# A fourth score buffer for stick-breaking attention, overlaid on the norm scratch, with the value products of two heads interleaved

A Trainium2 kernel in raw Bass, reviewed for correctness before it was run.

## The reference

~~~python
import jax, jax.numpy as jnp
from jax import lax
import numpy as np
D_MODEL = 1024
BATCH = 1
SEQ = 512
DEPTH = 1
N_MEM = 256
D_MIX = D_MODEL
POOL_WIDTH = D_MIX // 2
POOL_WINDOWS = (2, 4, 8, 16)
POOL_GROUPS = len(POOL_WINDOWS)
POOL_GROUP_DIM = POOL_WIDTH // POOL_GROUPS
SGU_WIDTH = D_MIX - POOL_WIDTH
SGU_HEADS = 4
SGU_HEAD_DIM = SGU_WIDTH // SGU_HEADS
CHUNK = 128
D_IN_PROJ = POOL_WIDTH + 2 * SGU_WIDTH
XATTN_HEADS = 4
XATTN_HEAD_DIM = D_MODEL // XATTN_HEADS
D_FF = 2816
CONV_WIDTH = 3
EPS = 1e-6
def rmsnorm(x, g):
    xf = x.astype(jnp.float32)
    y = xf * lax.rsqrt(jnp.mean(xf * xf, axis=-1, keepdims=True) + EPS)
    return (y * g.astype(jnp.float32)).astype(x.dtype)
def layernorm_nobias(x, g):
    xf = x.astype(jnp.float32)
    mu = jnp.mean(xf, axis=-1, keepdims=True)
    xc = xf - mu
    y = xc * lax.rsqrt(jnp.mean(xc * xc, axis=-1, keepdims=True) + EPS)
    return (y * g.astype(jnp.float32)).astype(x.dtype)
def pool_mixer(p, pool_w, pool_scale):
    B, S, _ = p.shape
    pf = p.astype(jnp.float32)
    c = jnp.pad(jnp.cumsum(pf, axis=1), ((0, 0), (1, 0), (0, 0)))
    t = jnp.arange(S)
    diffs = []
    for gi, win in enumerate(POOL_WINDOWS):
        sl = slice(gi * POOL_GROUP_DIM, (gi + 1) * POOL_GROUP_DIM)
        cg = c[..., sl]
        prev = jnp.pad(cg, ((0, 0), (win - 1, 0), (0, 0)))[:, :S]
        count = jnp.minimum(t + 1, win).astype(jnp.float32)[None, :, None]
        diffs.append((cg[:, 1:] - prev) / count - pf[..., sl])
    d = jnp.stack(diffs, axis=2).astype(p.dtype)
    y = jnp.einsum('bsgc,gcd->bsgd', d, pool_w).reshape(B, S, POOL_WIDTH)
    return y * pool_scale
def sgu_mixer(u, v, sgu_g, sgu_w, sgu_b):
    B, S, _ = u.shape
    vn = layernorm_nobias(v, sgu_g)
    vc = vn.reshape(B, S // CHUNK, CHUNK, SGU_HEADS, SGU_HEAD_DIM)
    mask = jnp.tril(jnp.ones((CHUNK, CHUNK), dtype=bool))
    w_masked = jnp.where(mask[None], sgu_w, jnp.zeros_like(sgu_w))
    z = jnp.einsum('hts,bnshd->bnthd', w_masked, vc) + sgu_b.T[:, :, None]
    return u * z.reshape(B, S, SGU_WIDTH)
def mem_cross_attention(xn, mem, mem_g, wq, wk, wv, wo):
    B, S, _ = xn.shape
    memn = rmsnorm(mem, mem_g)
    q = (xn @ wq).reshape(B, S, XATTN_HEADS, XATTN_HEAD_DIM)
    k = (memn @ wk).reshape(B, N_MEM, XATTN_HEADS, XATTN_HEAD_DIM)
    v = (memn @ wv).reshape(B, N_MEM, XATTN_HEADS, XATTN_HEAD_DIM)
    s = jnp.einsum('bshd,bmhd->bhsm', q, k).astype(jnp.float32) * (XATTN_HEAD_DIM ** -0.5)
    pr = jax.nn.softmax(s, axis=-1).astype(v.dtype)
    o = jnp.einsum('bhsm,bmhd->bshd', pr, v).reshape(B, S, D_MODEL)
    return o @ wo
def conv_ffn(xn, w_up, conv_w, conv_b, w_down):
    S = xn.shape[1]
    h = xn @ w_up
    hp = jnp.pad(h, ((0, 0), (CONV_WIDTH - 1, 0), (0, 0)))
    hc = conv_b + sum(conv_w[k] * hp[:, k:k + S] for k in range(CONV_WIDTH))
    gate, val = jnp.split(hc, 2, axis=-1)
    return (jax.nn.silu(gate) * val) @ w_down
def first_inputs(seed: int = 0) -> dict:
    key = jax.random.key(seed)
    ks = jax.random.split(key, 24)
    f32 = jnp.float32
    n = lambda k, shape, s: (jax.random.normal(k, shape, f32) * s)
    gain = lambda k, shape: 1.0 + 0.05 * jax.random.normal(k, shape, f32)
    L = DEPTH
    return {
        "x": jax.random.normal(ks[0], (BATCH, SEQ, D_MODEL), f32),
        "mem": jax.random.normal(ks[1], (BATCH, N_MEM, D_MODEL), f32),
        "norm_mix_g": gain(ks[2], (L, D_MODEL)),
        "w_in": n(ks[3], (L, D_MODEL, D_IN_PROJ), D_MODEL ** -0.5),
        "pool_w": n(ks[4], (L, POOL_GROUPS, POOL_GROUP_DIM, POOL_GROUP_DIM), POOL_GROUP_DIM ** -0.5),
        "pool_scale": 1.0 + 0.1 * jax.random.normal(ks[5], (L, POOL_WIDTH), f32),
        "sgu_g": gain(ks[6], (L, SGU_WIDTH)),
        "sgu_w": n(ks[7], (L, SGU_HEADS, CHUNK, CHUNK), CHUNK ** -0.5),
        "sgu_b": 1.0 + 0.05 * jax.random.normal(ks[8], (L, SGU_HEADS, CHUNK), f32),
        "w_out": n(ks[9], (L, D_MIX, D_MODEL), D_MIX ** -0.5),
        "norm_xattn_g": gain(ks[10], (L, D_MODEL)),
        "mem_norm_g": gain(ks[11], (L, D_MODEL)),
        "wq": n(ks[12], (L, D_MODEL, D_MODEL), D_MODEL ** -0.5),
        "wk": n(ks[13], (L, D_MODEL, D_MODEL), D_MODEL ** -0.5),
        "wv": n(ks[14], (L, D_MODEL, D_MODEL), D_MODEL ** -0.5),
        "wo": n(ks[15], (L, D_MODEL, D_MODEL), D_MODEL ** -0.5),
        "norm_ffn_g": gain(ks[16], (L, D_MODEL)),
        "w_up": n(ks[17], (L, D_MODEL, 2 * D_FF), D_MODEL ** -0.5),
        "conv_w": n(ks[18], (L, CONV_WIDTH, 2 * D_FF), CONV_WIDTH ** -0.5),
        "conv_b": n(ks[19], (L, 2 * D_FF), 0.02),
        "w_down": n(ks[20], (L, D_FF, D_MODEL), D_FF ** -0.5),
        "final_norm_g": gain(ks[21], (D_MODEL,)),
    }
def first_block(x, mem, norm_mix_g, w_in, pool_w, pool_scale, sgu_g, sgu_w, sgu_b, w_out,
              norm_xattn_g, mem_norm_g, wq, wk, wv, wo,
              norm_ffn_g, w_up, conv_w, conv_b, w_down, final_norm_g):
    h = x
    for l in range(DEPTH):
        xn = rmsnorm(h, norm_mix_g[l])
        proj = xn @ w_in[l]
        p = proj[..., :POOL_WIDTH]
        uv = jax.nn.gelu(proj[..., POOL_WIDTH:], approximate=False)
        u, v = uv[..., :SGU_WIDTH], uv[..., SGU_WIDTH:]
        y_pool = pool_mixer(p, pool_w[l], pool_scale[l])
        y_sgu = sgu_mixer(u, v, sgu_g[l], sgu_w[l], sgu_b[l])
        h = h + jnp.concatenate([y_pool, y_sgu], axis=-1) @ w_out[l]
        xn = rmsnorm(h, norm_xattn_g[l])
        h = h + mem_cross_attention(xn, mem, mem_norm_g[l], wq[l], wk[l], wv[l], wo[l])
        xn = rmsnorm(h, norm_ffn_g[l])
        h = h + conv_ffn(xn, w_up[l], conv_w[l], conv_b[l], w_down[l])
    return rmsnorm(h, final_norm_g)
ATTN_HEADS = 8
HEAD_DIM = 64
ATTN_WIDTH = ATTN_HEADS * HEAD_DIM
CONV_WIDTH_2 = D_MODEL - ATTN_WIDTH
CONV_KERNEL = 31
FFN_KERNEL = 3
BLOCK_Q = 128
IN_WIDTH = 3 * ATTN_WIDTH + 2 * CONV_WIDTH_2
def rms_norm(x, g):
    xf = x.astype(jnp.float32)
    y = xf * lax.rsqrt(jnp.mean(xf * xf, axis=-1, keepdims=True) + EPS)
    return (y * g.astype(jnp.float32)).astype(x.dtype)
def layer_norm(x, g, b):
    xf = x.astype(jnp.float32)
    mu = jnp.mean(xf, axis=-1, keepdims=True)
    xc = xf - mu
    var = jnp.mean(xc * xc, axis=-1, keepdims=True)
    y = xc * lax.rsqrt(var + EPS) * g.astype(jnp.float32) + b.astype(jnp.float32)
    return y.astype(x.dtype)
def causal_depthwise_conv(x, w, b):
    k_width, channels = w.shape
    y = lax.conv_general_dilated(
        x, w[:, None, :].astype(x.dtype),
        window_strides=(1,), padding=[(k_width - 1, 0)],
        dimension_numbers=("NWC", "WIO", "NWC"),
        feature_group_count=channels)
    return y + b.astype(x.dtype)
def stick_breaking_attention(q, k, v):
    seq = q.shape[1]
    scale = q.shape[-1] ** -0.5
    outs = []
    for start in range(0, seq, BLOCK_Q):
        end = min(start + BLOCK_Q, seq)
        qb = q[:, start:end].astype(jnp.float32)
        kb = k[:, :end].astype(jnp.float32)
        vb = v[:, :end].astype(jnp.float32)
        z = jnp.einsum("bqhd,bkhd->bhqk", qb, kb) * scale
        t_idx = start + jnp.arange(end - start)[:, None]
        s_idx = jnp.arange(end)[None, :]
        mask = s_idx < t_idx
        log_beta = jax.nn.log_sigmoid(z)
        log_one_minus = jnp.where(mask, jax.nn.log_sigmoid(-z), 0.0)
        tail = lax.cumsum(log_one_minus, axis=3, reverse=True) - log_one_minus
        weights = jnp.where(mask, jnp.exp(log_beta + tail), 0.0)
        outs.append(jnp.einsum("bhqk,bkhd->bqhd", weights, vb))
    return jnp.concatenate(outs, axis=1).astype(v.dtype)
def second_inputs(seed: int = 0) -> dict:
    key = jax.random.key(seed)
    ks = jax.random.split(key, 16)
    f32 = jnp.float32
    out_scale = (2.0 * DEPTH) ** -0.5
    def nrm(k, shape, s):
        return jax.random.normal(k, shape, f32) * s
    return {
        "x": jax.random.normal(ks[0], (BATCH, SEQ, D_MODEL), f32),
        "norm1_g": 1.0 + nrm(ks[1], (DEPTH, D_MODEL), 0.02),
        "w_in": nrm(ks[2], (DEPTH, D_MODEL, IN_WIDTH), D_MODEL ** -0.5),
        "q_norm_g": 1.0 + nrm(ks[3], (DEPTH, HEAD_DIM), 0.02),
        "k_norm_g": 1.0 + nrm(ks[4], (DEPTH, HEAD_DIM), 0.02),
        "conv_dw_w": nrm(ks[5], (DEPTH, CONV_KERNEL, CONV_WIDTH_2), CONV_KERNEL ** -0.5),
        "conv_dw_b": nrm(ks[6], (DEPTH, CONV_WIDTH_2), 0.01),
        "conv_ln_g": 1.0 + nrm(ks[7], (DEPTH, CONV_WIDTH_2), 0.02),
        "conv_ln_b": nrm(ks[8], (DEPTH, CONV_WIDTH_2), 0.01),
        "w_out": nrm(ks[9], (DEPTH, D_MODEL, D_MODEL), D_MODEL ** -0.5 * out_scale),
        "norm2_g": 1.0 + nrm(ks[10], (DEPTH, D_MODEL), 0.02),
        "w_up": nrm(ks[11], (DEPTH, D_MODEL, 2 * D_FF), D_MODEL ** -0.5),
        "ffn_dw_w": nrm(ks[12], (DEPTH, FFN_KERNEL, D_FF), FFN_KERNEL ** -0.5),
        "ffn_dw_b": nrm(ks[13], (DEPTH, D_FF), 0.01),
        "w_down": nrm(ks[14], (DEPTH, D_FF, D_MODEL), D_FF ** -0.5 * out_scale),
    }
def second_block(x, norm1_g, w_in, q_norm_g, k_norm_g, conv_dw_w, conv_dw_b,
              conv_ln_g, conv_ln_b, w_out, norm2_g, w_up, ffn_dw_w, ffn_dw_b,
              w_down):
    bsz, seq, _ = x.shape
    splits = [ATTN_WIDTH, 2 * ATTN_WIDTH, 3 * ATTN_WIDTH, 3 * ATTN_WIDTH + CONV_WIDTH_2]
    for layer in range(DEPTH):
        h = rms_norm(x, norm1_g[layer])
        proj = h @ w_in[layer]
        q, k, v, glu_a, glu_b = jnp.split(proj, splits, axis=-1)
        q = rms_norm(q.reshape(bsz, seq, ATTN_HEADS, HEAD_DIM), q_norm_g[layer])
        k = rms_norm(k.reshape(bsz, seq, ATTN_HEADS, HEAD_DIM), k_norm_g[layer])
        v = v.reshape(bsz, seq, ATTN_HEADS, HEAD_DIM)
        attn = stick_breaking_attention(q, k, v).reshape(bsz, seq, ATTN_WIDTH)
        c = glu_a * jax.nn.sigmoid(glu_b)
        c = causal_depthwise_conv(c, conv_dw_w[layer], conv_dw_b[layer])
        c = jax.nn.silu(layer_norm(c, conv_ln_g[layer], conv_ln_b[layer]))
        mixed = jnp.concatenate([attn, c], axis=-1) @ w_out[layer]
        x = x + mixed
        h = rms_norm(x, norm2_g[layer])
        gate, val = jnp.split(h @ w_up[layer], 2, axis=-1)
        gate = jax.nn.silu(causal_depthwise_conv(gate, ffn_dw_w[layer], ffn_dw_b[layer]))
        x = x + (gate * val) @ w_down[layer]
    return x
def setup_inputs(seed=0):
    out = dict(first_inputs(seed))
    for name, value in second_inputs(seed + 1).items():
        if name != "x":
            out[name + "_2"] = value
    return out
def reference(
    x, mem, norm_mix_g, w_in, pool_w, pool_scale, sgu_g, sgu_w, sgu_b, w_out, norm_xattn_g,
    mem_norm_g, wq, wk, wv, wo, norm_ffn_g, w_up, conv_w, conv_b, w_down, final_norm_g,
    norm1_g_2, w_in_2, q_norm_g_2, k_norm_g_2, conv_dw_w_2, conv_dw_b_2, conv_ln_g_2,
    conv_ln_b_2, w_out_2, norm2_g_2, w_up_2, ffn_dw_w_2, ffn_dw_b_2, w_down_2,
):
    x = first_block(
        x, mem, norm_mix_g, w_in, pool_w, pool_scale, sgu_g, sgu_w, sgu_b, w_out, norm_xattn_g,
        mem_norm_g, wq, wk, wv, wo, norm_ffn_g, w_up, conv_w, conv_b, w_down, final_norm_g,
    )
    return second_block(
        x, norm1_g_2, w_in_2, q_norm_g_2, k_norm_g_2, conv_dw_w_2, conv_dw_b_2, conv_ln_g_2,
        conv_ln_b_2, w_out_2, norm2_g_2, w_up_2, ffn_dw_w_2, ffn_dw_b_2, w_down_2,
    )
_drawn_inputs = setup_inputs
def setup_inputs(seed=0):
    import zlib
    import numpy as np
    out = dict(_drawn_inputs(seed))
    spreads = {}
    factors = {'sgu_g': 3.735,
     'sgu_b': 2.856,
     'norm_xattn_g': 8.0,
     'mem_norm_g': 7.955,
     'conv_b': 4.377,
     'norm1_g_2': 5.606,
     'q_norm_g_2': 8.0,
     'k_norm_g_2': 8.0,
     'conv_dw_b_2': 8.0,
     'conv_ln_g_2': 24.484,
     'conv_ln_b_2': 47.431,
     'norm2_g_2': 5.4,
     'ffn_dw_b_2': 31.167,
     'norm_ffn_g': 3.893}
    for name, (base, spread) in spreads.items():
        noise = np.random.default_rng([zlib.crc32(name.encode()), seed]).standard_normal(out[name].shape)
        drawn = base * np.exp(spread * noise) if base else spread * noise
        out[name] = __import__('jax').numpy.asarray(drawn.astype(out[name].dtype))
    for name, factor in factors.items():
        out[name] = (out[name] * factor).astype(out[name].dtype)
    return out
~~~

## The kernel before

This version passed the check below.

Parts that the change does not touch are left out, as marked.

~~~python
from contextlib import ExitStack
import concourse.bass as bass
import numpy as np
from concourse import mybir
F32 = mybir.dt.float32
F32R = mybir.dt.float32r
ACT = mybir.ActivationFunctionType
ALU = mybir.AluOpType
AX = mybir.AxisListType
P = 128
D = 1024
DT = D // P
SEQ = 512
ST = SEQ // P
MEM = 256
MT = MEM // P
FF = 2816
FT = FF // P
EPS = 1e-6
POOL_WINDOWS = (2, 4, 8, 16)
PAD = 16
XH = 4
HEADS = 8
HD = 64
TAPS = 31
FFN_CHUNKS = (8, 8, 6)
BLK = 8 * P
RING = 4
AUX = 4
INP_BANKS = (6, 7, 2, 3)
X_SCORES = (6, 4)
X_VALUES = 2
Z_MAX = 40.0
FAR_BELOW = -1e30
MEMK = 0
MEMV = MEMK + 8
INV = MEMV + 8
INP = INV + 4
INU = INP + 4
WOUT = INU + 4
WQ = WOUT + 8
WO = WQ + 8
FFN1 = WO + 8
FFN_BLOCKS = 2 * FT + DT * len(FFN_CHUNKS)
GLU = FFN1 + FFN_BLOCKS
V2 = GLU + 8
QK = V2 + 4
WOUT2 = QK + 8
FFN2 = WOUT2 + 8
BLOCKS = FFN2 + FFN_BLOCKS
USE_LAG = 4
COLS = {}
# ... lines 53 to 60 left out
N_COLS = _n
NORM_MEM, NORM_MIX, NORM_XATTN, NORM_FFN, NORM_FINAL, NORM_ONE, NORM_TWO = range(7)
TILE0 = {NORM_MEM: 0, NORM_MIX: 8, NORM_XATTN: 16, NORM_FFN: 24, NORM_ONE: 32, NORM_TWO: 40}
SQ0 = {NORM_MEM: 0, NORM_MIX: 8, NORM_XATTN: 16, NORM_FFN: 24, NORM_FINAL: 32, NORM_TWO: 48}
class Count:
    def __init__(self):
        self.base, self.k = 0, 0
    def tick(self):
        self.k += 1
        return self.now()
    def now(self):
        return self.base + self.k
    def enter(self, i, per):
        self.start, self.per = self.base + self.k, per
# ... lines 75 to 78 left out
def ffn_plan(first):
    out, b, p = [], first, 0
    for n in FFN_CHUNKS:
        out.append((b, n, p, b + 2 * n))
        b += 2 * n + DT
        p += n
    return out
def build(nc, a_mem, a_x, a_cols, a_mats, a_corr, a_w, a_out):
    ctx = ExitStack()
    with ctx:
        def sb(name, shape, dt=F32):
            return ctx.enter_context(nc.sbuf_tensor(name, shape, dt))
        def sem(name):
            return ctx.enter_context(nc.semaphore(name))
# ... lines 93 to 103 left out
        def units(first, n):
            return slab[:, first * SEQ:(first + n) * SEQ]
        k1 = units(0, 4).rearrange("p (m t) -> p m t", t=MEM)
        v1 = units(4, 4).rearrange("p (m d) -> p m d", d=D)
# ... lines 108 to 110 left out
        WP = PAD + SEQ
# ... lines 112 to 124 left out
        k2 = units(4, 4).rearrange("p (m t) -> p m t", t=SEQ)
        v2 = units(8, 4).rearrange("p (m d) -> p m d", d=SEQ)
        conv_in = units(12, 4).rearrange("p (m t) -> p m t", t=SEQ)
        conv = units(16, 4).rearrange("p (m t) -> p m t", t=SEQ)
        STICK = SEQ * ST - P * (ST * (ST - 1) // 2)
        stick = slab[:, 20 * SEQ:20 * SEQ + 3 * STICK].rearrange("p (b t) -> p b t", t=STICK)
        cols = sb("cols", [P, N_COLS])
        corr = sb("corr", [P, 4, PAD])
        gain_12 = sb("gain_12", [P, DT])
        ident = sb("ident", [P, P])
        ones = sb("ones", [P, 1])
        half = sb("half", [P, 2])
        minus_half = sb("minus_half", [P, 8])
        mask_incl = sb("mask_incl", [P, P])
        far_below = sb("far_below", [P, P])
        ident_r = sb("ident_r", [P, P], F32R)
        far_below_r = sb("far_below_r", [P, P], F32R)
        neg_tri = sb("neg_tri", [P, P])
        neg_ones = sb("neg_ones", [P, P])
        z_max = sb("z_max", [P, 1])
        sq = sb("sq", [P, 2, SEQ])
        ssq = sb("ssq", [P, 2, SEQ])
        later_sums = sb("later_sums", [P, 2, 3 * P])
        rstd_bc = sb("rstd_bc", [P, SEQ])
        final_bc = sb("final_bc", [P, SEQ])
        var = sb("var", [P, 8])
        rcol = sb("rcol", [P, 8, ST])
        wide = sb("wide", [P, ST, P])
        bn = sb("bn", [P, ST, 6])
        bna = sb("bna", [P, ST, 2])
        tiny = sb("tiny", [P, 4, 8])
        top = sb("top", [P, XH, ST])
        rsum = sb("rsum", [P, XH, ST])
        ps = ctx.enter_context(nc.psum_tensor("ps", [P, 8, SEQ], F32))
        def col(name, k):
            return cols[:, bass.ds(COLS[name] + k, 1)]
        loaded_mem0, loaded_mem1, loaded_x0, loaded_x1 = sem("loaded_mem0"), sem("loaded_mem1"), sem("loaded_x0"), sem("loaded_x1")
        loaded_cols, loaded_mats = sem("loaded_cols"), sem("loaded_mats")
        w_loaded = [sem(f"w_loaded{s}") for s in range(RING)]
        w_hi_ready, w_lo_ready = sem("w_hi_ready"), sem("w_lo_ready")
        blocks_done, banks_freed = sem("blocks_done"), sem("banks_freed")
        consts0, consts, rounded, gain_ready = sem("consts0"), sem("consts"), sem("rounded"), sem("gain_ready")
        vstep, astep = sem("vstep"), sem("astep")
        tile_hi, tile_lo = sem("tile_hi"), sem("tile_lo")
        sq_ready, sq_added = sem("sq_ready"), sem("sq_added")
        sums_ready, var_ready, rcol_ready = sem("sums_ready"), sem("var_ready"), sem("rcol_ready")
        wide_ready, spread_ready = sem("wide_ready"), sem("spread_ready")
        y_hi_ready, y_lo_ready = sem("y_hi_ready"), sem("y_lo_ready")
        v_scaled, v_gelu, v_var, v_rstd, vn_ready = (sem(n) for n in ("v_scaled", "v_gelu", "v_var", "v_rstd", "vn_ready"))
        u_gelu, pooled, pool_done, z_done, sgu_masked = (sem(n) for n in ("u_gelu", "pooled", "pool_done", "z_done", "sgu_masked"))
        sgu_bias_in, sgu_prod = sem("sgu_bias_in"), sem("sgu_prod")
        x_scores, x_top, x_exp, x_probs, x_turned, x_copied, x_out = (
            sem(n) for n in ("x_scores", "x_top", "x_exp", "x_probs", "x_turned", "x_copied", "x_out"))
        f_scaled, f_base, f_silu, f_prod = (sem(n) for n in ("f_scaled", "f_base", "f_silu", "f_prod"))
        glu_sig, glu_done, conv_init = sem("glu_sig"), sem("glu_done"), sem("conv_init")
        qk_sums, qk_var, qk_rstd, qk_wide, qk_spread, qk_ready = (
            sem(n) for n in ("qk_sums", "qk_var", "qk_rstd", "qk_wide", "qk_spread", "qk_ready"))
        s_z, s_min, s_exp, s_log, s_sp, s_cum, s_att, s_out = (
            sem(n) for n in ("s_z", "s_min", "s_exp", "s_log", "s_sp", "s_cum", "s_att", "s_out"))
        ln_sum, ln_sums, ln_col, ln_wide, ln_spread, ln_xc, ln_sq, ln_var, ln_rstd, ln_norm, ln_silu = (
            sem(n) for n in ("ln_sum", "ln_sums", "ln_col", "ln_wide", "ln_spread", "ln_xc", "ln_sq", "ln_var",
# ... lines 186 to 188 left out
        stored = sem("stored")
        def z_of(hd):
            return ps[:, 3 * (hd % 2):3 * (hd % 2) + 3, :].rearrange("p a t -> p (a t)")[:, 0:STICK]
        def qk_banks(t):
            return (AUX, AUX + 1) if t < 6 else (6, 7)
        Y_MIX, Y_X, Y_F1, Y_MIX2, Y_F2 = 0, 8, 16, 16 + FT, 24 + FT
        block = ctx.enter_context(nc.Block())
        @block.sync
# ... lines 197 to 219 left out
        def _(pool):
# ... lines 221 to 242 left out
            select(ident[:], ALU.not_equal, 1.0, 0, -1, 1)
            select(half[:, 0:1], ALU.is_ge, 0.0, HD - 1, 0, -1)
            select(half[:, 1:2], ALU.is_ge, 0.0, -HD, 0, 1)
            select(mask_incl[:], ALU.is_ge, 0.0, 0, 1, -1)
# ... lines 247 to 277 left out
        def _(act):
# ... lines 279 to 298 left out
            def square(src, gain, n):
                if n >= 2:
                    act.wait_ge(sq_added, n - 1)
                nc.scalar.activation(sq[:, n % 2, 0:src.shape[1]], src, ACT.Square, scale=gain).then_inc(sq_ready, 1)
            def split_gain(dst, src, gain):
                nc.scalar.activation(dst, src, ACT.Copy, scale=gain).then_inc(tile_hi, 1)
# ... lines 305 to 374 left out
            def x_softmax(hd):
                act.wait_ge(x_top, hd + 1)
                for t in range(ST):
                    nc.scalar.activation(probs[:, hd % 2, t, :], ps[:, X_SCORES[hd % 2] + t // 2, (t % 2) * MEM:(t % 2 + 1) * MEM],
                                         ACT.Exp, bias=top[:, hd, t:t + 1], scale=MEM ** -0.5,
                                         accum_out=rsum[:, hd, t:t + 1]).then_inc(x_exp, 1)
            def x_result(hd):
# ... lines 382 to 394 left out
            residual(WO, NORM_FFN, lambda m: col("norm_ffn_g", m))
            ffn(FFN1, True)
            act.wait_ge(gain_ready, 1)
            residual(ffn_plan(FFN1)[-1][3], NORM_FINAL, lambda m: gain_12[:, m:m + 1])
            nc.scalar.preload_act_table_set("sigmoid_and_others")
            for i in range(4):
                weights_hi_for(GLU + 2 * i)
                weights_hi_for(GLU + 2 * i + 1)
                act.wait_ge(banks_freed, GLU + 2 * i + 2 - USE_LAG)
                nc.scalar.activation(k2[:, i, :], k2[:, i, :], ACT.Sigmoid).then_inc(glu_sig, 1)
                act.wait_ge(glu_done, i + 1)
                nc.scalar.activation(conv[:, i, :], conv_in[:, i, :], ACT.Identity,
                                     scale=col("conv_dw_w_2", (TAPS - 1) * 4 + i),
                                     bias=col("conv_dw_b_2", i)).then_inc(conv_init, 1)
            for b in range(V2, QK):
                weights_hi_for(b)
            nc.scalar.preload_act_table_set("natural_log_exp_and_others")
            def s_logs(hd):
                t = stick[:, hd % 3, :]
                act.wait_ge(s_z, hd + 1)
                if hd >= 3:
                    act.wait_ge(s_out, hd - 2)
                nc.scalar.activation(t, z_of(hd), ACT.Relu, scale=-1.0, bias=z_max[:]).then_inc(s_min, 1)
                act.wait_ge(s_min, hd + 1)
                nc.scalar.activation(t, t, ACT.Exp, scale=-1.0, bias=z_max[:]).then_inc(s_exp, 1)
                act.wait_ge(s_exp, hd + 1)
                nc.scalar.activation(t, t, ACT.Ln, bias=1.0).then_inc(s_log, 1)
            act.wait_ge(consts0, 9)
            for t in range(8):
                act.wait_ge(banks_freed, QK + t + 1 - USE_LAG)
                if t >= 2:
                    act.wait_ge(qk_sums, t - 1)
                nc.scalar.activation(sq[:, t % 2, :], (q2, k2)[t % 2][:, t // 2, :], ACT.Square).then_inc(qk_square, 1)
                weights_hi_for(QK + t)
                if t == 4:
                    s_logs(0)
            def s_weights(hd):
                act.wait_ge(s_cum, hd + 1)
                nc.scalar.activation(stick[:, hd % 3, :], z_of(hd), ACT.Exp).then_inc(s_att, 1)
            s_weights(0)
            for hd in range(HEADS):
                if hd + 1 < HEADS:
                    s_logs(hd + 1)
                if hd >= 1:
                    s_weights(hd)
                if hd == 5:
                    for i in range(4):
                        act.wait_ge(ln_xc, i + 1)
                        nc.scalar.activation(conv_in[:, i, :], conv[:, i, :], ACT.Square).then_inc(ln_square, 1)
                if hd % 2 == 0 and hd >= 2:
                    act.wait_ge(s_out, hd)
                    nc.scalar.activation(y_hi[:, hd // 2 - 1, :], ps[:, 6, :], ACT.Copy).then_inc(y_hi_ready, 1)
            nc.scalar.preload_act_table_set("silu_and_others")
            for i in range(4):
                act.wait_ge(ln_norm, i + 1)
                nc.scalar.activation(conv[:, i, :], conv[:, i, :], ACT.Silu, scale=col("conv_ln_g_2", i),
                                     bias=col("conv_ln_b_2", i)).then_inc(ln_silu, 1)
            act.wait_ge(s_out, HEADS)
            nc.scalar.activation(y_hi[:, 3, :], ps[:, 6, :], ACT.Copy).then_inc(y_hi_ready, 1)
            for i in range(4):
# ... lines 455 to 459 left out
        def _(dve):
            own = Count()
            def multiply_by_rstd(out, b, bank, width=SEQ):
                dve.wait_ge(blocks_done, b + 1)
                return nc.vector.tensor_tensor(out, ps[:, bank, 0:width], rstd_bc[:, 0:width], ALU.mult)
            def add_squares(n, which, first, width=SEQ):
                dve.wait_ge(sq_ready, n + 1)
                dst = ssq[:, which, 0:width]
                if first:
                    nc.vector.tensor_copy(dst, sq[:, n % 2, 0:width]).then_inc(sq_added, 1)
                else:
                    dve.wait_ge(sq_added, n)
                    nc.vector.tensor_tensor(dst, dst, sq[:, n % 2, 0:width], ALU.add).then_inc(sq_added, 1)
            def split_gain_lo(n, dst, src, gain, hi):
                dve.wait_ge(tile_hi, n + 1)
                nc.vector.scalar_tensor_tensor(out=dst, in0=src, scalar=gain, in1=hi.bitcast(F32), op0=ALU.mult,
                                               op1=ALU.subtract).then_inc(tile_lo, 1)
            def split_lo(dst, src, hi, n):
                dve.wait_ge(y_hi_ready, n + 1)
                nc.vector.tensor_tensor(dst, src, hi.bitcast(F32), ALU.subtract).then_inc(y_lo_ready, 1)
            def variance(n, count, sizes=ST, sums=None):
                dve.wait_ge(sums_ready, n + 1 if n <= NORM_FINAL else n)
                nc.vector.tensor_scalar(var[:, 0:sizes], ps[:, AUX, 0:sizes], 1.0 / count, EPS, ALU.mult,
                                        ALU.add).then_inc(var_ready, 1)
            def spread(n, wides, sizes=ST, dst=None):
# ... lines 485 to 487 left out
                dve.wait_ge(spread_ready, wides)
                nc.vector.tensor_copy(rstd_bc[:, 0:sizes * P], ps[:, AUX + 1, 0:sizes * P]).then_inc(vstep, 1)
                own.tick()
                dve.wait_ge(vstep, own.now())
# ... lines 492 to 627 left out
            for t in range(4):
                multiply_by_rstd(u[:, t, :], INU + t, t).then_inc(banks_freed, 1)
                if t == 0:
                    for g in range(4):
                        dve.wait_ge(y_hi_ready, Y_MIX + g + 1)
                        nc.vector.scalar_tensor_tensor(out=y_lo[:, g, :], in0=ps[:, AUX + g, :], scalar=col("pool_scale", g),
                                                       in1=y_hi[:, g, :].bitcast(F32), op0=ALU.mult,
                                                       op1=ALU.subtract).then_inc(y_lo_ready, 1)
            def sgu_bias(g):
                dve.wait_ge(z_done, g + 1)
# ... lines 638 to 697 left out
            spread(NORM_FFN, 4)
            ffn(FFN1, True)
            residual(ffn_plan(FFN1)[-1][3], NORM_FINAL, lambda m: gain_12[:, m:m + 1])
            variance(NORM_FINAL, D)
# ... lines 702 to 725 left out
            taps_done = Count()
            def conv_taps(n):
                for _ in range(n):
                    if not tap_order:
                        return
                    i, j = tap_order.pop(0)
                    if j == 1:
                        dve.wait_ge(conv_init, i + 1)
                    else:
                        dve.wait_ge(ln_sum, taps_done.now() - 1)
                    nc.vector.scalar_tensor_tensor(out=conv[:, i, j:], in0=conv_in[:, i, 0:SEQ - j],
                                                   scalar=col("conv_dw_w_2", (TAPS - 1 - j) * 4 + i),
                                                   in1=conv[:, i, j:], op0=ALU.mult, op1=ALU.add).then_inc(ln_sum, 1)
                    taps_done.tick()
            for i in range(4):
                multiply_by_rstd(q2[:, i, :], GLU + 2 * i, (2 * i) % RING).then_inc(banks_freed, 1)
                multiply_by_rstd(k2[:, i, :], GLU + 2 * i + 1, (2 * i + 1) % RING).then_inc(banks_freed, 1)
                dve.wait_ge(banks_freed, GLU + 2 * i + 2 - USE_LAG)
                dve.wait_ge(glu_sig, i + 1)
                nc.vector.tensor_tensor(conv_in[:, i, :], q2[:, i, :], k2[:, i, :], ALU.mult).then_inc(glu_done, 1)
                if i == 0:
                    final_rstd()
                else:
                    conv_taps((0, 9, 10, 14)[i])
            conv_taps(26)
            dve.wait_ge(blocks_done, V2 + 4)
            for t in range(ST):
                nc.vector.tensor_scalar(v2[:, t, :], ps[:, t, :], rcol[:, NORM_ONE, t:t + 1], None, ALU.mult).then_inc(banks_freed, 1)
            def qk_square_sums(t):
                dve.wait_ge(qk_sums, t + 1)
                if t >= 2:
                    dve.wait_ge(qk_rstd, t - 1)
                nc.vector.tensor_scalar(tiny[:, t % 2, :], ps[:, qk_banks(t)[0], 0:8], 1.0 / HD, EPS, ALU.mult, ALU.add).then_inc(qk_var, 1)
            def qk_scale(t):
                dve.wait_ge(qk_rstd, t + 1)
                nc.vector.tensor_scalar(wide[:].rearrange("p a (b c) -> p (a b) c", b=2),
                                        tiny[:, 2 + t % 2, :].rearrange("p (a b) -> p a b", b=1).broadcast_to([P, 8, HD]),
                                        HD ** -0.5 if t % 2 == 0 else 1.0, None, ALU.mult).then_inc(qk_wide, 1)
            def qk_apply(t):
                dst = (q2, k2)[t % 2][:, t // 2, :]
                dve.wait_ge(qk_spread, t + 1)
                nc.vector.scalar_tensor_tensor(out=dst, in0=dst, scalar=col(("q_norm_g_2", "k_norm_g_2")[t % 2], 0),
                                               in1=ps[:, qk_banks(t)[1], :], op0=ALU.mult, op1=ALU.mult).then_inc(qk_ready, 1)
            AT = (0, 512, 1024, 896)
            def s_softplus(hd):
                t = stick[:, hd % 3, :]
                dve.wait_ge(s_log, hd + 1)
                nc.vector.tensor_tensor(t, z_of(hd), t, ALU.max).then_inc(vstep, 1)
                own.tick()
                dve.wait_ge(vstep, own.now())
                later = later_sums[:, hd % 2, :]
                if hd >= 2:
                    dve.wait_ge(s_cum, hd - 1)
                for dst, a, b in ((later[:, 0:P], t[:, AT[2] + P:AT[2] + 2 * P], t[:, AT[3]:AT[3] + P]),
                                  (later[:, P:2 * P], t[:, AT[1] + P:AT[1] + 2 * P], t[:, AT[2]:AT[2] + P])):
                    nc.vector.tensor_tensor(dst, a, b, ALU.add).then_inc(vstep, 1)
                    own.tick()
                dve.wait_ge(vstep, own.now())
                nc.vector.tensor_tensor(later[:, 2 * P:3 * P], t[:, AT[1] + 2 * P:AT[1] + 3 * P], later[:, 0:P],
                                        ALU.add).then_inc(s_sp, 1)
            for t in range(8 + 1):
                if t < 8:
                    multiply_by_rstd((q2, k2)[t % 2][:, t // 2, :], QK + t, 6 + t % 2).then_inc(banks_freed, 1)
                if 2 <= t < 8:
                    qk_apply(t - 2)
                if 1 <= t <= 8:
                    qk_square_sums(t - 1)
                    conv_taps((0, 6, 6, 6, 6, 6, 4, 1, 1)[t])
                if 1 <= t < 8:
                    qk_scale(t - 1)
                if t == 6:
                    s_softplus(0)
                if t == 8:
                    qk_apply(6)
                    qk_scale(7)
                    qk_apply(7)
            def ln_mean_sum():
                assert not tap_order
                dve.wait_ge(ln_sum, taps_done.now())
                nc.vector.tensor_tensor(ssq[:, 0, :], conv[:, 0, :], conv[:, 1, :], ALU.add).then_inc(vstep, 1)
                nc.vector.tensor_tensor(ssq[:, 1, :], conv[:, 2, :], conv[:, 3, :], ALU.add).then_inc(vstep, 1)
                own.tick()
                own.tick()
# ... lines 809 to 832 left out
                nc.vector.tensor_scalar(wide[:], rcol[:, 7, :].rearrange("p (a b) -> p a b", b=1).broadcast_to([P, ST, P]),
                                        -1.0, None, ALU.mult).then_inc(ln_wide, 1)
            def ln_apply():
                dve.wait_ge(ln_spread, 2)
                for i in range(4):
                    nc.vector.tensor_tensor(conv[:, i, :], ps[:, 7, :], conv[:, i, :], ALU.mult).then_inc(ln_norm, 1)
            for hd in range(HEADS):
                if hd == 4:
                    ln_mean()
                if hd == 6:
                    ln_square_sum()
                if hd == 7:
                    ln_rstd_wide()
                if hd + 1 < HEADS:
                    s_softplus(hd + 1)
                conv_taps((9, 8, 8, 0, 0, 0, 0, 0)[hd])
                if hd % 2 == 0 and hd >= 2:
                    split_lo(y_lo[:, hd // 2 - 1, :], ps[:, 6, :], y_hi[:, hd // 2 - 1, :], Y_MIX2 + hd // 2 - 1)
                if hd in (3, 5):
                    final_norm(range(4 * (hd // 5), 4 * (hd // 5) + 4))
                if hd == 2:
                    ln_mean_sum()
                if hd == 4:
                    ln_centre()
                if hd == 6:
                    ln_variance()
                if hd == 7:
                    ln_apply()
            split_lo(y_lo[:, 3, :], ps[:, 6, :], y_hi[:, 3, :], Y_MIX2 + 3)
            for i in range(4):
                split_lo(y_lo[:, 4 + i, :], conv[:, i, :], y_hi[:, 4 + i, :], Y_MIX2 + 4 + i)
            dve.wait_ge(final_done, DT)
            residual(WOUT2, NORM_TWO, lambda m: col("norm2_g_2", m))
# ... lines 866 to 873 left out
        def _(pe):
            def three(out, w, x, first, last):
                pe.matmul(out, w[0], x[0], start=first, stop=False)
                pe.matmul(out, w[0], x[1], start=False, stop=False)
                return pe.matmul(out, w[1], x[0], start=False, stop=last)
            def features(b, use, s, x, kt=8, width=SEQ, ready=None, bank=None, behind=RING, order=None,
                         begin=True, end=True):
                bank = s if bank is None else bank
                order = order or range(kt)
# ... lines 883 to 886 left out
                for n, k in enumerate(order):
                    if ready is not None:
                        pe.wait_ge(*ready(n if kt == len(order) else k))
                    c = slice(k * P, (k + 1) * P)
                    mm = three(ps[:, bank, 0:width], (w_hi[:, s, c], w_lo[:, s, c]),
                               (x[0][:, k, 0:width], x[1][:, k, 0:width]), begin and n == 0, end and n == len(order) - 1)
                if end:
                    mm.then_inc(blocks_done, 1)
            def tokens(first, use, x, nt, bank0, ready=None):
                pe.wait_ge(banks_freed, use + 1 - RING + nt - 1)
                for s in range(4):
                    pe.wait_ge(w_lo_ready, first + s + 1)
                    for kk in range(2):
                        k = 2 * s + kk
                        if ready is not None:
                            pe.wait_ge(*ready(k))
                        c = slice(kk * SEQ, (kk + 1) * SEQ)
                        for t in range(nt):
                            tok = slice(t * P, (t + 1) * P)
                            out = ps[:, bank0 + t, :]
                            pe.matmul(out, x[0][:, k, tok], w_hi[:, s, c], start=k == 0, stop=False)
                            pe.matmul(out, x[1][:, k, tok], w_hi[:, s, c], start=False, stop=False)
                            mm = pe.matmul(out, x[0][:, k, tok], w_lo[:, s, c], start=False, stop=k == DT - 1)
                    mm.then_inc(blocks_done, 1)
            def square_sums(added, sizes=ST, which=(0,)):
                pe.wait_ge(sq_added, added)
                for i, w in enumerate(which):
                    for t in range(sizes):
                        mm = pe.matmul(ps[:, AUX, i * ST + t:i * ST + t + 1], ssq[:, w, t * P:(t + 1) * P], ones[:],
                                       start=True, stop=True)
                mm.then_inc(sums_ready, 1)
            def turn_wide(n, sizes=ST):
                pe.wait_ge(wide_ready, n)
                for t in range(sizes):
                    mm = pe.transpose(ps[:, AUX + 1, t * P:(t + 1) * P], wide[:, t, :], ident[:])
                mm.then_inc(spread_ready, 1)
            def tile_ready(norm):
                return lambda k: (tile_lo, TILE0[norm] + k + 1)
            def y_ready(y0):
                return lambda k: (y_lo_ready, y0 + k + 1)
            xg, yy = (xg_hi, xg_lo), (y_hi, y_lo)
            pe.wait_ge(consts, 6)
# ... lines 929 to 941 left out
            for t in range(4):
                features(INU + t, INU + t - USE_LAG, t, xg)
                if t == 0:
                    for g in range(4):
                        pe.wait_ge(pooled, g + 1)
                        pe.matmul(ps[:, AUX + g, :], pool_w[:, g, :], pp[:, g, PAD:], start=True, stop=True).then_inc(pool_done, 1)
            pe.wait_ge(vn_ready, ST)
            pe.wait_ge(sgu_masked, 1)
            for hd in range(4):
                pe.wait_ge(y_lo_ready, Y_MIX + hd + 1)
                for c in range(ST):
                    mm = pe.matmul(ps[:, AUX + hd, c * P:(c + 1) * P], vtok[:, c, hd * P:(hd + 1) * P], sgu_w[:, hd, :],
                                   start=True, stop=True)
                mm.then_inc(z_done, 1)
            for ks in (range(4), range(4, 8)):
                for m in range(3):
# ... lines 958 to 961 left out
            def x_scores_of(hd):
# ... lines 963 to 965 left out
                for t in range(ST):
# ... lines 967 to 969 left out
                    if t % 2:
                        mm.then_inc(x_scores, 1)
            def x_turn(hd):
                if hd == 0:
                    pe.wait_ge(banks_freed, WQ + 4 - USE_LAG)
                else:
                    pe.wait_ge(y_lo_ready, Y_X + 2 * hd)
                pe.wait_ge(x_probs, ST * (hd + 1))
                for m in range(MT):
                    for t in range(ST):
                        mm = pe.transpose(ps[:, X_VALUES + m, t * P:(t + 1) * P], probs[:, hd % 2, t, m * P:(m + 1) * P], ident[:])
                    mm.then_inc(x_turned, 1)
            def x_values(hd):
                pe.wait_ge(x_copied, 2 * (hd + 1))
                for d in range(2):
                    for m in range(MT):
                        mm = pe.matmul(ps[:, X_VALUES + d, :], v1[:, m, (2 * hd + d) * P:(2 * hd + d + 1) * P], probs_t[:, m, :],
                                       start=m == 0, stop=m == MT - 1)
                    mm.then_inc(x_out, 1)
            def output(m, ks, begin=False, end=False):
                features(WO + m, WO + m - USE_LAG, m % RING, yy, ready=y_ready(Y_X), order=ks, begin=begin, end=end,
# ... lines 991 to 1013 left out
            x_values(2)
            output(0, (0, 1, 2, 3), begin=True)
            x_turn(3)
            output(1, (0, 1, 2, 3), begin=True)
            x_values(3)
            output(0, (4, 5))
            output(1, (4, 5))
            output(0, (6, 7), end=True)
            output(1, (6, 7), end=True)
            for m in range(2, DT):
                features(WO + m, WO + m - USE_LAG, m % RING, yy)
# ... lines 1025 to 1057 left out
            def qk_sum(t):
# ... lines 1059 to 1061 left out
                for c in range(ST):
                    mm = pe.matmul(ps[:, qk_banks(t)[0], 2 * c:2 * c + 2], sq[:, t % 2, c * P:(c + 1) * P], half[:], start=True, stop=True)
                mm.then_inc(qk_sums, 1)
            def qk_turn(t):
                if t >= 1:
# ... lines 1067 to 1070 left out
                for c in range(ST):
                    mm = pe.transpose(ps[:, qk_banks(t)[1], c * P:(c + 1) * P], wide[:, c, :], ident[:])
                mm.then_inc(qk_spread, 1)
            TILES = ((0, 0, 512), (1, 0, 384), (2, 0, 256), (1, 384, 128))
            AT = (0, 512, 1024, 896)
            def s_scores(hd):
                if hd == 0:
                    pe.wait_ge(banks_freed, QK - USE_LAG)
                    pe.wait_ge(qk_ready, 2)
                    pe.wait_ge(rounded, 2)
                elif hd == 1:
                    pe.wait_ge(qk_ready, 6)
                else:
                    if hd == 6:
                        pe.wait_ge(qk_ready, 8)
                    pe.wait_ge(s_att, hd - 1)
                r = slice(HD * (hd % 2), HD * (hd % 2) + HD)
                for tile in (0, 1, 3, 2):
                    bank, at, n = TILES[tile]
                    pe.matmul(ps[:, 3 * (hd % 2) + bank, at:at + n], k2[r, hd // 2, tile * P:(tile + 1) * P],
                                   q2[r, hd // 2, tile * P:], start=tile != 3, stop=False, skip_group_check=True)
                    mm = pe.matmul(ps[:, 3 * (hd % 2) + bank, at:at + P], ident_r[:], far_below_r[:], start=False, stop=False,
                                   skip_group_check=True)
                mm.then_inc(s_z, 1)
            def s_cumulate(hd):
                t = stick[:, hd % 3, :]
                later = later_sums[:, hd % 2, :]
                pe.wait_ge(s_sp, hd + 1)
                def add(tile, col0, n, w, src):
                    bank, at, _ = TILES[tile]
                    return pe.matmul(ps[:, 3 * (hd % 2) + bank, at + col0:at + col0 + n], w[:], src, start=False, stop=True,
                                     skip_group_check=True)
                for tile in range(ST):
                    add(tile, 0, TILES[tile][2], neg_tri, t[:, AT[tile]:AT[tile] + TILES[tile][2]])
                add(2, P, P, neg_ones, t[:, AT[3]:AT[3] + P])
                add(1, P, P, neg_ones, t[:, AT[2]:AT[2] + P])
                add(1, 2 * P, P, neg_ones, later[:, 0:P])
                add(0, P, P, neg_ones, t[:, AT[1]:AT[1] + P])
                add(0, 2 * P, 2 * P, neg_ones, later[:, P:3 * P]).then_inc(s_cum, 1)
            def s_values(hd):
                t = stick[:, hd % 3, :]
                r = slice(HD * (hd % 2), HD * (hd % 2) + HD)
                if hd == 0:
                    pe.wait_ge(qk_var, 8)
                elif hd % 2 == 0:
                    pe.wait_ge(y_lo_ready, Y_MIX2 + hd // 2)
                pe.wait_ge(s_att, hd + 1)
                for tile in range(ST):
                    mm = pe.matmul(ps[r, 6, tile * P:], v2[:, tile, hd * HD:(hd + 1) * HD],
                                   t[:, AT[tile]:AT[tile] + TILES[tile][2]], start=tile == 0, stop=tile == ST - 1,
                                   skip_group_check=True)
                mm.then_inc(s_out, 1)
            def ln_column_sums(n):
                if n == 0:
                    pe.wait_ge(ln_col, 1)
                else:
                    pe.wait_ge(ln_sq, 3)
                for c in range(ST):
                    mm = pe.matmul(ps[:, 7, c:c + 1], ssq[:, 0, c * P:(c + 1) * P], ones[:], start=True, stop=True)
                mm.then_inc(ln_sums, 1)
            def ln_turn(n):
                pe.wait_ge(ln_wide, n + 1)
                for c in range(ST):
                    mm = pe.transpose(ps[:, 7, c * P:(c + 1) * P], wide[:, c, :], ident[:])
                mm.then_inc(ln_spread, 1)
            for t in range(8):
                features(QK + t, QK + t - USE_LAG, t % RING, xg, bank=6 + t % 2, behind=2 if t >= 2 else 0)
# ... lines 1138 to 1143 left out
            s_cumulate(0)
            s_scores(1)
            qk_sum(7)
            qk_turn(6)
            s_values(0)
            qk_turn(7)
            def output2(m, ks, begin=False, end=False):
                features(WOUT2 + m, WOUT2 + m - USE_LAG, m % RING, yy, ready=y_ready(Y_MIX2), order=ks, begin=begin, end=end)
            for hd in range(1, HEADS):
                if hd + 1 < HEADS:
                    s_scores(hd + 1)
                else:
                    pe.wait_ge(s_att, 7)
                    output2(0, (0, 1), begin=True)
                s_cumulate(hd)
                if hd >= 2:
                    s_values(hd - 1)
                if hd in (3, 6):
                    ln_column_sums(hd // 3 - 1)
                if hd in (4, 7):
                    ln_turn(hd // 3 - 1)
            output2(0, (2,))
            s_values(HEADS - 1)
            output2(1, (0, 1, 2), begin=True)
            output2(2, (0, 1, 2), begin=True)
            for m in range(3):
                output2(m, (3,))
            for m in range(3):
                output2(m, (4, 5, 6, 7), end=True)
            for m in range(3, DT):
                features(WOUT2 + m, WOUT2 + m - USE_LAG, m % RING, yy)
            ffn(FFN2, NORM_TWO, 7, Y_F2)
def _feature_blocks(w):
    k, m = w.shape
    return w.reshape(k // P, P, m // P, P).transpose(2, 1, 0, 3).reshape(m // P, P, k)
def _token_blocks(w):
    return w.reshape(4, 2, P, SEQ).transpose(0, 2, 1, 3).reshape(4, P, BLK)
def _ffn_blocks(up, down, halves):
    ups = _feature_blocks(up)
    out, pair = [], 0
    for n in FFN_CHUNKS:
# ... lines 1185 to 1187 left out
        pair += n
    return out
def kernel(**inputs):
    import concourse.bacc as _bacc
# ... lines 1192 to 1194 left out
    def columns(v):
        return v.reshape(-1, P).T
    parts = []
    for name in COLS:
# ... lines 1199 to 1229 left out
    args = [nc.dram_tensor(n, v.shape, F32, kind="ExternalInput").ap() for n, v in arrays.items()]
    args.append(nc.dram_tensor("out_t", (P, DT, SEQ), F32, kind="ExternalOutput").ap())
    build(nc, *args)
    r = _run(nc, [arrays], core_ids=[0])
    out = np.asarray(r.results[0]["out_t"])
    return out.transpose(1, 0, 2).reshape(D, SEQ).T.reshape(1, SEQ, D)
~~~

## The change

The second block's attention keeps per-head scores in `stick`, a ring of three buffers. This version adds a fourth by packing `sq` and `rstd_bc` into one tensor `norm_tmp` and reusing it for every fourth head once the q/k norms have finished with it. With four buffers the scalar engine can run further ahead, and the value products of an even and an odd head are issued tile by tile together, so that their matmuls into the two partition halves of bank 6 sit next to each other. The convolution taps on the vector engine are redistributed slightly to fit the new timing.

~~~diff
--- before.py
+++ after.py
@@ -141,12 +141,13 @@
         far_below_r = sb("far_below_r", [P, P], F32R)
         neg_tri = sb("neg_tri", [P, P])
         neg_ones = sb("neg_ones", [P, P])
         z_max = sb("z_max", [P, 1])
-        sq = sb("sq", [P, 2, SEQ])
+        norm_tmp = sb("norm_tmp", [P, 3, SEQ])
+        sq = norm_tmp[:, 0:2, :]
         ssq = sb("ssq", [P, 2, SEQ])
         later_sums = sb("later_sums", [P, 2, 3 * P])
-        rstd_bc = sb("rstd_bc", [P, SEQ])
+        rstd_bc = norm_tmp[:, 2, :]
         final_bc = sb("final_bc", [P, SEQ])
         var = sb("var", [P, 8])
         rcol = sb("rcol", [P, 8, ST])
         wide = sb("wide", [P, ST, P])
@@ -157,8 +158,12 @@
         rsum = sb("rsum", [P, XH, ST])
         ps = ctx.enter_context(nc.psum_tensor("ps", [P, 8, SEQ], F32))
         def col(name, k):
             return cols[:, bass.ds(COLS[name] + k, 1)]
+        def stick_of(hd):
+            if hd % 4 < 3:
+                return stick[:, hd % 4, :]
+            return norm_tmp[:].rearrange("p a t -> p (a t)")[:, 0:STICK]
         loaded_mem0, loaded_mem1, loaded_x0, loaded_x1 = sem("loaded_mem0"), sem("loaded_mem1"), sem("loaded_x0"), sem("loaded_x1")
         loaded_cols, loaded_mats = sem("loaded_cols"), sem("loaded_mats")
         w_loaded = [sem(f"w_loaded{s}") for s in range(RING)]
         w_hi_ready, w_lo_ready = sem("w_hi_ready"), sem("w_lo_ready")
@@ -409,12 +414,14 @@
             for b in range(V2, QK):
                 weights_hi_for(b)
             nc.scalar.preload_act_table_set("natural_log_exp_and_others")
             def s_logs(hd):
-                t = stick[:, hd % 3, :]
+                t = stick_of(hd)
                 act.wait_ge(s_z, hd + 1)
-                if hd >= 3:
-                    act.wait_ge(s_out, hd - 2)
+                if hd == 3:
+                    act.wait_ge(qk_sums, 8)
+                elif hd >= 4:
+                    act.wait_ge(s_out, hd - 3)
                 nc.scalar.activation(t, z_of(hd), ACT.Relu, scale=-1.0, bias=z_max[:]).then_inc(s_min, 1)
                 act.wait_ge(s_min, hd + 1)
                 nc.scalar.activation(t, t, ACT.Exp, scale=-1.0, bias=z_max[:]).then_inc(s_exp, 1)
                 act.wait_ge(s_exp, hd + 1)
@@ -429,9 +436,9 @@
                 if t == 4:
                     s_logs(0)
             def s_weights(hd):
                 act.wait_ge(s_cum, hd + 1)
-                nc.scalar.activation(stick[:, hd % 3, :], z_of(hd), ACT.Exp).then_inc(s_att, 1)
+                nc.scalar.activation(stick_of(hd), z_of(hd), ACT.Exp).then_inc(s_att, 1)
             s_weights(0)
             for hd in range(HEADS):
                 if hd + 1 < HEADS:
                     s_logs(hd + 1)
@@ -745,9 +752,9 @@
                 nc.vector.tensor_tensor(conv_in[:, i, :], q2[:, i, :], k2[:, i, :], ALU.mult).then_inc(glu_done, 1)
                 if i == 0:
                     final_rstd()
                 else:
-                    conv_taps((0, 9, 10, 14)[i])
+                    conv_taps((0, 9, 10, 13)[i])
             conv_taps(26)
             dve.wait_ge(blocks_done, V2 + 4)
             for t in range(ST):
                 nc.vector.tensor_scalar(v2[:, t, :], ps[:, t, :], rcol[:, NORM_ONE, t:t + 1], None, ALU.mult).then_inc(banks_freed, 1)
@@ -767,9 +774,9 @@
                 nc.vector.scalar_tensor_tensor(out=dst, in0=dst, scalar=col(("q_norm_g_2", "k_norm_g_2")[t % 2], 0),
                                                in1=ps[:, qk_banks(t)[1], :], op0=ALU.mult, op1=ALU.mult).then_inc(qk_ready, 1)
             AT = (0, 512, 1024, 896)
             def s_softplus(hd):
-                t = stick[:, hd % 3, :]
+                t = stick_of(hd)
                 dve.wait_ge(s_log, hd + 1)
                 nc.vector.tensor_tensor(t, z_of(hd), t, ALU.max).then_inc(vstep, 1)
                 own.tick()
                 dve.wait_ge(vstep, own.now())
@@ -789,9 +796,9 @@
                 if 2 <= t < 8:
                     qk_apply(t - 2)
                 if 1 <= t <= 8:
                     qk_square_sums(t - 1)
-                    conv_taps((0, 6, 6, 6, 6, 6, 4, 1, 1)[t])
+                    conv_taps((0, 6, 6, 6, 6, 6, 5, 2, 1)[t])
                 if 1 <= t < 8:
                     qk_scale(t - 1)
                 if t == 6:
                     s_softplus(0)
@@ -844,9 +851,9 @@
                 if hd == 7:
                     ln_rstd_wide()
                 if hd + 1 < HEADS:
                     s_softplus(hd + 1)
-                conv_taps((9, 8, 8, 0, 0, 0, 0, 0)[hd])
+                conv_taps((9, 8, 7, 0, 0, 0, 0, 0)[hd])
                 if hd % 2 == 0 and hd >= 2:
                     split_lo(y_lo[:, hd // 2 - 1, :], ps[:, 6, :], y_hi[:, hd // 2 - 1, :], Y_MIX2 + hd // 2 - 1)
                 if hd in (3, 5):
                     final_norm(range(4 * (hd // 5), 4 * (hd // 5) + 4))
@@ -1092,9 +1099,9 @@
                     mm = pe.matmul(ps[:, 3 * (hd % 2) + bank, at:at + P], ident_r[:], far_below_r[:], start=False, stop=False,
                                    skip_group_check=True)
                 mm.then_inc(s_z, 1)
             def s_cumulate(hd):
-                t = stick[:, hd % 3, :]
+                t = stick_of(hd)
                 later = later_sums[:, hd % 2, :]
                 pe.wait_ge(s_sp, hd + 1)
                 def add(tile, col0, n, w, src):
                     bank, at, _ = TILES[tile]
@@ -1106,21 +1113,22 @@
                 add(1, P, P, neg_ones, t[:, AT[2]:AT[2] + P])
                 add(1, 2 * P, P, neg_ones, later[:, 0:P])
                 add(0, P, P, neg_ones, t[:, AT[1]:AT[1] + P])
                 add(0, 2 * P, 2 * P, neg_ones, later[:, P:3 * P]).then_inc(s_cum, 1)
-            def s_values(hd):
-                t = stick[:, hd % 3, :]
-                r = slice(HD * (hd % 2), HD * (hd % 2) + HD)
-                if hd == 0:
+            def s_values(*heads):
+                if heads[0] == 0:
                     pe.wait_ge(qk_var, 8)
-                elif hd % 2 == 0:
-                    pe.wait_ge(y_lo_ready, Y_MIX2 + hd // 2)
-                pe.wait_ge(s_att, hd + 1)
+                elif heads[0] % 2 == 0:
+                    pe.wait_ge(y_lo_ready, Y_MIX2 + heads[0] // 2)
+                pe.wait_ge(s_att, heads[-1] + 1)
                 for tile in range(ST):
-                    mm = pe.matmul(ps[r, 6, tile * P:], v2[:, tile, hd * HD:(hd + 1) * HD],
-                                   t[:, AT[tile]:AT[tile] + TILES[tile][2]], start=tile == 0, stop=tile == ST - 1,
-                                   skip_group_check=True)
-                mm.then_inc(s_out, 1)
+                    for hd in heads:
+                        r = slice(HD * (hd % 2), HD * (hd % 2) + HD)
+                        mm = pe.matmul(ps[r, 6, tile * P:], v2[:, tile, hd * HD:(hd + 1) * HD],
+                                       stick_of(hd)[:, AT[tile]:AT[tile] + TILES[tile][2]], start=tile == 0,
+                                       stop=tile == ST - 1, skip_group_check=True)
+                        if tile == ST - 1:
+                            mm.then_inc(s_out, 1)
             def ln_column_sums(n):
                 if n == 0:
                     pe.wait_ge(ln_col, 1)
                 else:
@@ -1155,10 +1163,12 @@
                 else:
                     pe.wait_ge(s_att, 7)
                     output2(0, (0, 1), begin=True)
                 s_cumulate(hd)
-                if hd >= 2:
-                    s_values(hd - 1)
+                if hd == 2:
+                    s_values(1)
+                elif hd % 2 == 0:
+                    s_values(hd - 2, hd - 1)
                 if hd in (3, 6):
                     ln_column_sums(hd // 3 - 1)
                 if hd in (4, 7):
                     ln_turn(hd // 3 - 1)
~~~

## The check

The check is the build for the chip, then a run in the instruction-level simulator with its race detector on. The run must end, and the outputs must be finite and agree with the reference within bounds. The ways it can end:

A. it passes
B. a data race: two accesses to the same memory (SBUF, PSUM or DRAM) that nothing orders, a PSUM bank conflict among them
C. a semaphore race: a wait that different increments can meet, or an increment or clear that is not ordered with a wait and can change what the wait sees
D. deadlock or hang: instructions wait on each other for ever, whether the build finds the cycle, the simulator stops, or the run times out
E. NaN or inf turns up in an output or on the way
F. wrong values: finite, but they differ from the reference by more than the check allows
G. a read of memory that was never written or still holds another tile's data, or an access out of bounds
H. the build refuses the kernel: no space, an operand or instruction that the hardware rules do not allow, or a check of the builder such as low-precision accumulation
I. the chip stops the program with an error

## The review, before the run

**Overlay size and layout.** `STICK` is 2048 − 768 = 1280 columns and `norm_tmp` has 1536. `stick_of(3)` and `stick_of(7)` therefore cover both `sq` slots and the first 256 columns of `rstd_bc`. The views are contiguous F32, and total SBUF is unchanged.

**First reuse of the scratch, `s_logs(3)`.**
- The last PE read of `sq` is `qk_sum(7)`, and `act.wait_ge(qk_sums, 8)` covers it.
- The last DVE read of `rstd_bc` before the overlay is `multiply_by_rstd` for `QK + 7`. ACT already waited for that through `banks_freed` before its square at t = 7.
- The final norm has its own `final_bc`. Safe.

**Return to norm use.** ACT writes `sq` for `NORM_TWO` only after its `act.wait_ge(s_out, HEADS)`, so the order is right if that wait is met.

**Ring of four.** Head hd overwrites the slot of hd − 4, and `act.wait_ge(s_out, hd - 3)` means that head's value product is done. `s_out` increments stay in head order inside a pair, because head 2's last matmul precedes head 3's. Safe.

**Bank 6.** Even and odd heads write partitions 0–63 and 64–127. These are separate quadrants, so interleaved `start` flags do not clear each other's written bits. Pairs start on an even head and wait for `y_lo_ready`, so ACT and DVE have finished reading. The lone `s_values(7)` has no such wait, but `output2(0, (2,))` before it waits for `Y_MIX2 + 3`.

**Taps.** 32 + 26 + 38 + 24 = 120 = 4 × 30, so `assert not tap_order` holds. The order of taps is unchanged.

**Value products, trip by trip on PE (the place that deserves the least trust).** The rule is now `if hd == 2: s_values(1)` and `elif hd % 2 == 0: s_values(hd - 2, hd - 1)`:
- before the loop: head 0
- hd = 1: none
- hd = 2: head 1
- hd = 3: none
- hd = 4: heads 2, 3
- hd = 5: none
- hd = 6: heads 4, 5
- hd = 7: none, since 7 is odd
- after the loop: the unchanged `s_values(HEADS - 1)`, head 7 only

Head 6 is never issued. The old code issued it at hd = 7 through `s_values(hd - 1)`. The tail call should have become `s_values(HEADS - 2, HEADS - 1)`.

**Counts.** `s_out` gets one increment per head issued: 1 + 1 + 2 + 2 + 1 = 7. Earlier waits are met:
- `s_logs(7)` needs 4.
- The `y_hi` copies need 2, 4 and 6.

After the SiLU loop ACT runs `act.wait_ge(s_out, HEADS)`, which needs 8. No other instruction increments `s_out`.

**What then stops.**
- ACT never writes `y_hi[:, 3, :]`.
- DVE stops in `split_lo(y_lo[:, 3, :], ..., Y_MIX2 + 3)`, waiting for `y_hi_ready`.
- PE stops in `output2(0, (3,))`, waiting for `y_lo_ready` at `Y_MIX2 + 4`.

All three wait for ever. The missing head would also leave head 4's values in partitions 0–63, but ACT never gets as far as reading them.

**Could something fail earlier?**
- The cross-waits up to hd = 7 resolve. `s_values(2, 3)` needs `s_att` 4, which ACT gives in its hd = 3 trip.
- `s_values(4, 5)` needs `s_att` 6, from ACT's hd = 5 trip, and `y_lo_ready` from DVE's hd = 4 trip.
- The layer-norm steps (`ln_turn(0)`, `ln_xc`, `ln_square`, `ln_column_sums(1)`) keep their order.
- No unordered access shows up on the overlay, and every read follows a write.
- Nothing in the operands breaks a build rule.

Chances: A 2%, B 3%, C 1%, D 91%, E 0.5%, F 1%, G 0.5%, H 1%, I 0%.

Forecast: D

## The result

The version deadlocked.

~~~text
DeadlockException: Deadlock detected!
simulate(): machine quiescent with 52 timeline(s) still parked — deadlock:
  core 0 I-1716: parked on SemWait { wait: SyncWait { sync_type: semaphore, id: 170, ant_name: Some("s_out"), wait_mode: sem_ge_imm, wait_value: Some(8), wait_reg: None }, receive_overhead_ns: 8 }
  core 0 I-1718: parked on DeviceAcquire { device: Engine { engine: Activation, component: WAIT_STAGE }, role: OTHER, parts: DeviceParts { mask: 65535, mode: 0 } }
  core 0 I-1720: parked on DeviceAcquire { device: Engine { engine: Activation, component: WAIT_STAGE }, role: OTHER, parts: DeviceParts { mask: 65535, mode: 0 } }
  core 0 I-1722: parked on DeviceAcquire { device: Engine { engine: Activation, component: WAIT_STAGE }, role: OTHER, parts: DeviceParts { mask: 65535, mode: 0 } }
  core 0 I-1724: parked on DeviceAcquire { device: Engine { engine: Activation, component: WAIT_STAGE }, role: OTHER, parts: DeviceParts { mask: 65535, mode: 0 } }
  core 0 I-1726: parked on DeviceAcquire { device: Engine { engine: Activation, component: WAIT_STAGE }, role: OTHER, parts: DeviceParts { mask: 65535, mode: 0 } }
  core 0 I-1728: parked on DeviceAcquire { device: Engine { engine: Activation, component: WAIT_STAGE }, role: OTHER, parts: DeviceParts { mask: 65535, mode: 0 } }
  core 0 I-1730: parked on DeviceAcquire { device: Engine { engine: Activation, component: WAIT_STAGE }, role: OTHER, parts: DeviceParts { mask: 65535, mode: 0 } }
  core 0 I-3714: parked on SemWait { wait: SyncWait { sync_type: semaphore, id: 129, ant_name: Some("y_hi_ready"), wait_mode: sem_ge_imm, wait_value: Some(42), wait_reg: None }, receive_overhead_ns: 7 }
  core 0 I-3716: parked on DeviceAcquire { device: Engine { engine: DVE, component: WAIT_STAGE }, role: OTHER, parts: DeviceParts { mask: 65535, mode: 0 } }
  core 0 I-3718: parked on DeviceAcquire { device: Engine { engine: DVE, component: WAIT_STAGE }, role: OTHER, parts: DeviceParts { mask: 65535, mode: 0 } }
  core 0 I-3720: parked on DeviceAcquire { device: Engine { engine: DVE, component: WAIT_STAGE }, role: OTHER, parts: DeviceParts { mask: 65535, mode: 0 } }
  core 0 I-3722: parked on DeviceAcquire { device: Engine { engine: DVE, component: WAIT_STAGE }, role: OTHER, parts: DeviceParts { mask: 65535, mode: 0 } }
  core 0 I-3724: parked on DeviceAcquire { device: Engine { engine: DVE, component: WAIT_STAGE }, role: OTHER, parts: DeviceParts { mask: 65535, mode: 0 } }
[cut]
~~~

## The repair

A later version passed the same check. Against the failing version:

~~~diff
--- before.py
+++ after.py
@@ -1167,19 +1167,19 @@
                 if hd == 2:
                     s_values(1)
                 elif hd % 2 == 0:
                     s_values(hd - 2, hd - 1)
                 if hd in (3, 6):
                     ln_column_sums(hd // 3 - 1)
                 if hd in (4, 7):
                     ln_turn(hd // 3 - 1)
             output2(0, (2,))
-            s_values(HEADS - 1)
+            s_values(HEADS - 2, HEADS - 1)
             output2(1, (0, 1, 2), begin=True)
             output2(2, (0, 1, 2), begin=True)
             for m in range(3):
                 output2(m, (3,))
             for m in range(3):
                 output2(m, (4, 5, 6, 7), end=True)
             for m in range(3, DT):
                 features(WOUT2 + m, WOUT2 + m - USE_LAG, m % RING, yy)
             ffn(FFN2, NORM_TWO, 7, Y_F2)
~~~

## Why

**The fault.** In the version before the change, PE issued one head per trip with `if hd >= 2: s_values(hd - 1)`. Trip hd = 7 issued head 6, and the call after the loop, `s_values(HEADS - 1)`, issued head 7. The change replaced the loop rule with

`if hd == 2: s_values(1)` / `elif hd % 2 == 0: s_values(hd - 2, hd - 1)`

and left the tail call as it was. Counted over PE's stream:

| Place | Heads issued | `s_out` after |
|---|---|---|
| before the loop | 0 | 1 |
| hd = 2 | 1 | 2 |
| hd = 4 | 2, 3 | 4 |
| hd = 6 | 4, 5 | 6 |
| tail `s_values(HEADS - 1)` | 7 | 7 |

Trips 1, 3, 5 and 7 issue none, because those numbers are odd. Head 6 is issued nowhere. In the code shown, `s_values` is the only place that increments `s_out`, once per head, so the count stops at 7.

**How the message comes about.** The smaller waits are met. `s_logs(4)` to `s_logs(7)` need 1 to 4, and the `y_hi` copies inside ACT's loop need 2, 4 and 6. After the SiLU loop ACT runs `act.wait_ge(s_out, HEADS)`. That is the only shown wait on `s_out` with value 8, and it is the tool's `s_out`, `wait_value: Some(8)`.

The engines stand in this order:
- ACT is parked at that wait. The next instruction in its stream is the copy into `y_hi[:, 3, :]`, which would increment `y_hi_ready`.
- DVE is past its head loop, at `split_lo(y_lo[:, 3, :], ps[:, 6, :], y_hi[:, 3, :], Y_MIX2 + 3)`. `Y_MIX2` is 16 + FT = 38, and `split_lo` waits for n + 1 = 42. This is the tool's `y_hi_ready`, `wait_value: Some(42)`. The holder is ACT's copy, which lies behind ACT's parked wait.
- PE, by the code, stops at `output2(0, (3,))`. It waits there for `y_lo_ready` at `Y_MIX2 + 4` = 42, which DVE's parked split would provide.

This is more than a cycle. Nothing PE would run after that point increments `s_out`, so letting PE continue would not release ACT. The `DeviceAcquire` lines are instructions queued behind the two parked waits.

**The repair.** One line differs: `s_values(HEADS - 1)` becomes `s_values(HEADS - 2, HEADS - 1)`. It issues heads 6 and 7, so `s_out` reaches 8 and ACT, DVE and PE go on in turn. It also puts head 6's values into partitions 0–63 of bank 6, which would otherwise still hold head 4's.

With an even first head, the call also waits for `y_lo_ready` at `Y_MIX2 + 3`, so bank 6 has been read before it is overwritten. It is a cure: lowering ACT's wait to 7 would only have let ACT copy head 4's values as head 6's (not run).

**Lines with no part in it.** The overlay (`norm_tmp`, `stick_of`), the new waits in `s_logs`, the redistributed taps and the interleaved body of `s_values` are the same in the version that passed.

**Not settled.** The message is cut and shows no PE entry, so PE's exact stopping place comes from reading the code, of which lines 883 to 886 in `features` are not printed. The message gives the value waited for, not the value reached; 7 is counted from the code.

## On a chip

Yes, it would hang on a chip as well: ACT would wait for an eighth increment that no instruction makes. The Trainium skill's "Debugging Trainium Hangs" page lists an unsatisfiable set of semaphore waits as a cause of kernel hangs. No chip run is shown.

## The review in hindsight

The review was right in both letter and cause. The deciding step was to expand the new loop rule trip by trip on PE ("hd = 7: none, since 7 is odd") and then include the unchanged tail call, which gave "1 + 1 + 2 + 2 + 1 = 7" against a wait for 8.

The two waits it named on ACT and DVE are the ones the tool printed, with values 8 and 42. Its third, PE at `output2(0, (3,))`, does not appear in the part of the message that is printed. The line it said the tail call should have been is the line of the repair.

Its findings that the overlay, the ring of four, bank 6 and the 120 taps were safe agree with the later run, which passed with those lines unchanged, except that the lone `s_values(7)` call covered by the bank 6 finding was replaced by the repair.

## What to carry to other kernels

When work issued one item per trip is regrouped into pairs, write out the items for every trip, including the calls before and after the loop, and check that each index occurs exactly once. Then add up the semaphore increments and compare them with the largest wait, since smaller waits can all be met while the last one cannot. A tail call that the diff leaves untouched still has to be checked, because its share of the work depends on what the loop now leaves over.
